# A change to a kernel

A Trainium2 kernel in raw Bass. Each change is traced through the code before it is run; then its result is given, and at the end why.

## The inputs

From the reference program:

~~~python
D_MODEL = 1024
BATCH = 1
SEQ = 512
DEPTH = 1
DEC_BATCH = 1
DEC_SEQ = 1024
PAST_LEN = 128
H_RET = 8
DK_RET = 64
DV_RET = 64
RET_CHUNK = 128
H_MLA = 4
MLA_Q_RANK = 256
MLA_KV_RANK = 128
MLA_NOPE = 128
MLA_ROPE = 64
MLA_V = 128
Q_BLOCK = 128
ROPE_BASE = 10000.0
D_MIX = H_RET * DV_RET + H_MLA * MLA_V
D_IN = 2 * H_RET * DK_RET + 2 * H_RET * DV_RET + MLA_Q_RANK + MLA_KV_RANK + MLA_ROPE
N_GROUPS = 4
EXPERTS_PER_GROUP = 8
N_EXPERTS = N_GROUPS * EXPERTS_PER_GROUP
TOP_K = 2
D_EXPERT = 512
MOE_BLOCK = 128
EPS = 1e-6
kernel_name = 'hymba_retnet_mla_hmoe_encoder'
_drawn_inputs = setup_inputs
def setup_inputs(seed: int = 0) -> dict:
    key = jax.random.key(seed)
    ks = jax.random.split(key, 20)
    f32 = jnp.float32
    nrm = lambda k, shape, scale: jax.random.normal(k, shape, f32) * scale
    base_decay = -(5.0 + jnp.arange(H_RET, dtype=f32)) * math.log(2.0)
    return {
        'x_prompt': nrm(ks[0], (BATCH, SEQ, D_MODEL), 1.0),
        'x_sample': nrm(ks[1], (DEC_BATCH, DEC_SEQ, D_MODEL), 1.0),
        'g_mix': 1.0 + nrm(ks[2], (DEPTH, D_MODEL), 0.01),
        'w_in': nrm(ks[3], (DEPTH, D_MODEL, D_IN), D_MODEL ** -0.5),
        'ret_log_decay': base_decay[None, None, :] + nrm(ks[4], (DEPTH, 2, H_RET), 0.1),
        'ret_gn_g': 1.0 + nrm(ks[5], (DEPTH, H_RET * DV_RET), 0.01),
        'mla_q_norm_g': 1.0 + nrm(ks[6], (DEPTH, MLA_Q_RANK), 0.01),
        'w_q_up': nrm(ks[7], (DEPTH, MLA_Q_RANK, H_MLA * (MLA_NOPE + MLA_ROPE)), MLA_Q_RANK ** -0.5),
        'mla_kv_norm_g': 1.0 + nrm(ks[8], (DEPTH, MLA_KV_RANK), 0.01),
        'w_kv_up': nrm(ks[9], (DEPTH, MLA_KV_RANK, H_MLA * (MLA_NOPE + MLA_V)), MLA_KV_RANK ** -0.5),
        'w_out': nrm(ks[10], (DEPTH, D_MIX, D_MODEL), D_MIX ** -0.5),
        'g_ffn': 1.0 + nrm(ks[11], (DEPTH, D_MODEL), 0.01),
        'w_router_group': nrm(ks[12], (DEPTH, D_MODEL, N_GROUPS), D_MODEL ** -0.5),
        'w_router_expert': nrm(ks[13], (DEPTH, D_MODEL, N_EXPERTS), D_MODEL ** -0.5),
        'w_exp_gate': nrm(ks[14], (DEPTH, N_EXPERTS, D_MODEL, D_EXPERT), D_MODEL ** -0.5),
        'w_exp_up': nrm(ks[15], (DEPTH, N_EXPERTS, D_MODEL, D_EXPERT), D_MODEL ** -0.5),
        'w_exp_down': nrm(ks[16], (DEPTH, N_EXPERTS, D_EXPERT, D_MODEL), D_EXPERT ** -0.5),
        'g_final': 1.0 + nrm(ks[17], (D_MODEL,), 0.01),
    }
def setup_inputs(seed=0):
    import zlib
    import numpy as np
    out = dict(_drawn_inputs(seed))
    spreads = {}
    factors = {'g_mix': 3.03,
     'ret_gn_g': 5.763,
     'mla_q_norm_g': 8.0,
     'mla_kv_norm_g': 7.256,
     'g_ffn': 3.097,
     'g_final': 5.744}
    for name, (base, spread) in spreads.items():
        noise = np.random.default_rng([zlib.crc32(name.encode()), seed]).standard_normal(out[name].shape)
        drawn = base * np.exp(spread * noise) if base else spread * noise
        out[name] = __import__('jax').numpy.asarray(drawn.astype(out[name].dtype))
    for name, factor in factors.items():
        out[name] = (out[name] * factor).astype(out[name].dtype)
    return out
~~~

## The kernel

This version passes the check below. Parts that the changes do not touch are left out, as marked.

~~~python
from contextlib import ExitStack
import numpy as np
import concourse.bass as bass
from concourse import mybir
F32 = mybir.dt.float32
F32R = mybir.dt.float32r
BF16 = mybir.dt.bfloat16
I32 = mybir.dt.int32
U32 = mybir.dt.uint32
ALU = mybir.AluOpType
ACT = mybir.ActivationFunctionType
AX = mybir.AxisListType
# ... lines 13 to 16 left out
TILES = 12
TOK = TILES * P
HR, DR = 8, 64
# ... lines 20 to 25 left out
M_KT, M_V, M_CT = 0, 512, 1024
M_W = 1536
# ... lines 28 to 30 left out
        self.eng, self.sem, self.per, self.base, self.n = eng, sem, per, 0, 0
# ... lines 32 to 44 left out
    for half in (0, 1):
        body(0, half, False)
    with eng.Fori(1, tiles // 2 - 1) as r:
        for half in (0, 1):
            body(r, half, False)
    for half in (0, 1):
# ... lines 51 to 64 left out
def phase_sem(nc, sems, name):
    sems.append(nc.alloc_semaphore(name))
    return sems[-1]
SPACE_WORDS = 36504
class Space:
    KEYS, WORK, Q_HI, Q_LO, VALUES = 0, 8192, 12288, 17920, 14336
    ST, PARTS, TABS, KV, TURNED_HI, TURNED_LO = 14336, 18944, 19968, 23040, 25088, 29184
    ROPE, IDENT, ABSORB, SMALL = 33280, 34816, 34944, 36480
    def __init__(self, nc, base, shared, acc):
        self.nc, self.base, self.shared, self.acc = nc, base, shared, acc
        self.absorb, self.ident = self.words("absorb", Space.ABSORB, W_VT), self.words("ident", Space.IDENT, P)
        self.rope = self.words("rope", Space.ROPE, TILES * 2 * DR).rearrange("p (t a d) -> p t a d", t=TILES, a=2)
    def words(self, name, first, count, dt=F32):
        return self.nc.alloc_sbuf_tensor_at(name, [P, count], dt, offset=self.base + 4 * first)[:, :]
    def rounded(self, name, first, count):
        return self.words(name, first, count, F32R)
    def bank(self, i, count=1):
        return self.acc[:, 512 * i:512 * (i + count)]
def phase_project(nc, block, sems, space, lat, x_all, x_turned_all, w_in, g_mix, g_q, g_kv, rope, ident_d, log_decay, gn_g, dist_d, index_d, span_d,
                  mid, mixT, w_cat):
    shared, absorb, ident = space.shared, space.absorb, space.ident
    with ExitStack() as ctx:
        def sem(name):
            return phase_sem(nc, sems, "a_" + name)
        words, rounded = space.words, space.rounded
# ... lines 90 to 93 left out
        w_lo = [rounded("a_w_lo2", Space.KEYS + 4096, 4096), rounded("a_w_lo1", Space.KEYS, 4096), shared[:, 3 * KD * 512:4 * KD * 512]]
        w_lo = [half.rearrange("p (k n) -> p k n", k=KD) for half in w_lo]
        x_row, x_turned = words("a_x_row", Space.WORK, D), words("a_x_turned", Space.WORK + D, D)
        xT_hi = rounded("a_xT_hi", Space.WORK + 2 * D, 2 * D).rearrange("p (a n) -> p a n", a=2)
        xT_lo = rounded("a_xT_lo", Space.Q_HI, 2 * D).rearrange("p (a n) -> p a n", a=2)
        st = [absorb[:, t * 512:(t + 1) * 512] for t in range(3)]
        st += [words(f"a_st{t}", Space.ST + t * 512, 512) for t in range(N - 3)]
        st = [state.rearrange("p (h d) -> p h d", h=HR) for state in st]
        part1, part2 = words("a_part1", Space.PARTS, 512), words("a_part2", Space.PARTS + 512, 512)
        tok = words("a_tok", Space.TABS, 1024).rearrange("p (h a d) -> p h a d", h=HR, a=2)
        wqT = words("a_wqT", Space.TABS + 1024, 1024).rearrange("p (h i) -> p h i", h=HR)
        dmat = words("a_dmat", Space.TABS + 2048, 1024).rearrange("p (a b i) -> p a b i", a=2, b=HR // 2)
        kv = words("a_kv", Space.KV, 2048).rearrange("p (a n) -> p a n", a=2)
        qd, qs = (words(("a_qd", "a_qs")[i], Space.TURNED_HI + 1024 * i, 1024).rearrange("p (h i) -> p h i", h=HR) for i in range(2))
        late = [words(f"a_late{i}", Space.TURNED_HI + 2048 + 512 * i, 512) for i in range(4)]
        late += [words(f"a_late{4 + i}", Space.TURNED_LO + 2048 + 512 * i, 512) for i in range(2)]
        c_tok, ct = (words(("a_c_tok", "a_ct")[i], Space.TURNED_LO + 512 * i, 512) for i in range(2))
        gn_row, gq_row = words("a_gn_row", Space.TURNED_LO + 1024, RW), words("a_gq_row", Space.TURNED_LO + 1536, QRANK)
        gkv_row = words("a_gkv_row", Space.TURNED_LO + 1792, KVRANK)
        rope_sb = space.rope
        small = Map(words("a_small", Space.TURNED_LO + 3072, 1024), 0)
# ... lines 115 to 124 left out
        stage = late
        gate = late[0:2]
        sc = words("a_sc", Space.TURNED_HI + 3072, 1024).rearrange("p (a b i) -> p a b i", a=2, b=HR // 2)
# ... lines 128 to 134 left out
        bank = [space.bank(i) for i in range(8)]
# ... lines 136 to 141 left out
        def piece(m):
            g, k = m // KD, m % KD
            c0, w = COLS[g]
            return k, slice(c0, c0 + w), w_hi[:, SLOT[g], k, 0:w], w_lo[SLOT[g]][:, k, 0:w], stage[m % NST][:, 0:w]
# ... lines 146 to 151 left out
        s_pk, s_turn, s_krot, s_kw, s_kt, s_ktev = (sem(n) for n in ("pk", "turn", "krot", "kw", "kt", "ktev"))
# ... lines 153 to 157 left out
        s_ps, s_sc, s_o, s_osq, s_var, s_ort, s_rs, s_nrm = (
            sem(n) for n in ("ps", "sc", "o", "osq", "var", "ort", "rs", "nrm"))
        s_ret, s_rt, s_rtev = sem("ret"), sem("rt"), sem("rtev")
        s_pc, s_csq, s_croot, s_cinv, s_crs, s_kr, s_krr, s_ctok, s_ct, s_ctev = (
            sem(n) for n in ("pc", "csq", "croot", "cinv", "crs", "kr", "krr", "ctok", "ct", "ctev"))
        s_cst = lat.s_cst
# ... lines 164 to 179 left out
        s_rst = lat.s_rst
        @block.sync
        def _(sp):
# ... lines 183 to 196 left out
            def keep_kv(t):
                sp.wait_ge(s_ktev, t + 1)
                sp.wait_ge(s_vc, t + 1)
                sp.dma_start(mid[t][:, 0:1024], kv[:, t % 2, :]).then_inc(s_kvst[t % 2], 16)
            def load_kv(t):
# ... lines 202 to 206 left out
                sp.dma_start(kv[:, t % 2, :], mid[t][:, 0:1024]).then_inc(s_kv[t % 2], 16)
# ... lines 208 to 220 left out
                    load_row(n + 1)
                load_x(n + 2)
                keep_kv(n - 1)
            keep_kv(N - 1)
            load_kv(0)
            load_kv(1)
            for t in range(N):
                if t == 4:
                    sp.wait_ge(s_o, 3)
                    sp.dma_start(absorb, w_cat[:, 0:W_VT]).then_inc(lat.s_absorb, 16)
                if t + 2 < N:
                    load_x(N + t + 2)
                    if t:
                        load_kv(t + 1)
                elif t + 1 < N:
                    load_kv(t + 1)
# ... lines 237 to 243 stand in the diff
        @block.gpsimd
        def _(pool):
            nc.gpsimd.memset(eps[:], EPS).then_inc(s_eps, 1)
            pool.dma_start(rope_sb[:].rearrange("p t a d -> p t (a d)"),
                           rope.rearrange("t p a d -> p t (a d)")).then_inc(s_tabs, 16)
            pool.dma_start(dist, dist_d).then_inc(s_tabs, 16)
            pool.dma_start(spans, span_d).then_inc(s_tabs, 16)
            pool.dma_start(index[:], index_d).then_inc(s_tabs, 16)
            pool.dma_start(rate[:].rearrange("p a h -> p (a h)"),
                           log_decay.rearrange("a h -> (a h)").partition_broadcast(P)).then_inc(s_tabs, 16)
            for a in range(2):
                pool.dma_start(rate2[a * DR:(a + 1) * DR, :], log_decay[a].partition_broadcast(DR)).then_inc(s_tabs, 16)
            pool.dma_start(gq_row[:], g_q.partition_broadcast(P)).then_inc(s_tabs, 16)
            pool.dma_start(gkv_row[:], g_kv.partition_broadcast(P)).then_inc(s_tabs, 16)
            pool.dma_start(gn_row[:], gn_g.partition_broadcast(P)).then_inc(s_tabs, 16)
            w_v = w_in.rearrange("(p k) n -> p k n", k=KD)
# ... lines 260 to 280 left out
            lat.lower_tile(pool, 0)
            keep(N - 2)
            for t in range(1, 4):
                lat.lower_tile(pool, t)
            finish(N - 1)
            lat.lower_tile(pool, 4)
# ... lines 287 to 301 left out
        def _(pe):
# ... lines 303 to 380 left out
            def turn_latent(t):
# ... lines 382 to 385 left out
                ins.then_inc(s_ct, 1)
# ... lines 387 to 437 left out
        def _(act):
# ... lines 439 to 543 left out
            def take_latent(t):
                act.wait_ge(s_ct, t + 1)
                if t:
                    act.wait_ge(s_cst, 16 * t)
                nc.scalar.copy(ct[:], pT[:]).then_inc(s_ctev, 1)
# ... lines 549 to 576 left out
            for t in range(N):
# ... lines 578 to 580 left out
                    for m in range(G * KD, (G + 1) * KD):
                        split_w(m)
                if t >= 2:
                    take_turned(t - 2)
                latent_norm(t)
                take_queries(t, 0)
                if t:
                    square_out(t - 1)
                if t + 1 < N:
                    hi_of_x(N + t + 1)
                if t:
                    root_out(t - 1)
                take_queries(t, 1)
                if t == N - 1:
                    lat.upper_absorb(act)
                take_gate(t)
                take_latent(t)
# ... lines 598 to 604 stand in the diff
        def _(dve):
            def lo_of_x(n):
                dve.wait_ge(s_hi, n + 1)
                nc.vector.tensor_tensor(xT_lo[:, n % 2, :], x_turned, xT_hi[:, n % 2, :].bitcast(F32),
                                        ALU.subtract).then_inc(s_lo, 1)
            def split_w(m):
                k, _, hi, lo, raw = piece(m)
                dve.wait_ge(s_whi, m + 1)
                nc.vector.scalar_tensor_tensor(out=lo, in0=raw, scalar=g_col[:, k:k + 1], in1=hi.bitcast(F32),
                                               op0=ALU.mult, op1=ALU.subtract).then_inc(s_wlo, 1)
            def invert(t):
                one = slice(t, t + 1)
                dve.wait_ge(s_root, t + 1)
                nc.vector.reciprocal(rstd[:, one], root[:, one]).then_inc(s_rstd, 1)
            def center(t):
                v3 = kv[:, t % 2, 512:1024].rearrange("p (h d) -> p h d", h=HR)
                dve.wait_ge(s_vev, t + 1)
# ... lines 622 to 627 left out
            def rotate(n, src):
                t = n % N
                cos, sin = (rope_sb[:, t, a, :].unsqueeze(1).broadcast_to([P, HR, DR]) for a in range(2))
                x3, a3, b3 = (y.rearrange("p (h d) -> p h d", h=HR) for y in (src, part1[:], part2[:]))
                one = rstd[:, t:t + 1]
                dve.wait_ge(s_tabs, 160)
                dve.wait_ge(s_rstd, t + 1)
                nc.vector.scalar_tensor_tensor(out=a3, in0=x3, scalar=one, in1=cos, op0=ALU.mult, op1=ALU.mult)
                nc.vector.scalar_tensor_tensor(out=b3[:, :, 0:HW], in0=x3[:, :, HW:DR], scalar=one,
                                               in1=sin[:, :, 0:HW], op0=ALU.mult, op1=ALU.mult)
                nc.vector.scalar_tensor_tensor(out=b3[:, :, HW:DR], in0=x3[:, :, 0:HW], scalar=one,
                                               in1=sin[:, :, HW:DR], op0=ALU.mult, op1=ALU.mult).then_inc(s_turn, 1)
                dve.wait_ge(s_turn, n + 1)
                if n < N:
                    return nc.vector.tensor_tensor(k_tok, part1[:], part2[:], ALU.add)
                a4, b4 = (y.unsqueeze(2).broadcast_to([P, HR, 2, DR]) for y in (a3, b3))
                return nc.vector.tensor_tensor(tok[:], a4, b4, ALU.add)
            def turn_keys(t):
# ... lines 646 to 651 left out
                rotate(t, pK[t % 2][:]).then_inc(s_krot, 1)
# ... lines 653 to 695 left out
            def turn_queries(t):
# ... lines 697 to 704 left out
                rotate(N + t, pQ[:]).then_inc(s_qrot, 1)
# ... lines 706 to 722 left out
            def latent(t):
                dve.wait_ge(s_croot, t + 1)
                if t:
                    dve.wait_ge(s_ctok, t)
                    dve.wait_ge(s_ct, t)
# ... lines 728 to 821 left out
            lat.lower_absorb(dve)
            decayed(N - 1, 1)
            lat.lower_rest(dve)
            spread(N - 1)
            normalise(N - 1)
        return turn_last, take_last, bank_of_turned, bank_of_outputs
OUT_HI = ((15, 18), (16, 19), (11, 3), (0, 1), (2, 4), (14, 17), (26, 27), (10, 30))
OUT_LO = ((21, 24), (22, 25), (13, 8), (5, 6), (7, 9), (20, 23), (29, 28), (12, 31))
def out_piece(shared, table, k, c):
    first = table[k][c] * 512
    return shared[:, first:first + 512]
SCALE = float(NOPE + ROPE) ** -0.5
class Latent:
    def __init__(self, nc, space, mid, w_cat, sem):
        self.nc, self.mid, self.w_cat = nc, mid, w_cat
        shared, words, rounded = space.shared, space.words, space.rounded
        self.absorb, self.w_raw = space.absorb, words("c_w_raw", Space.WORK, W_CAT - W_VT)
        self.w_hi, self.w_lo = shared[:, 0:W_CAT], shared[:, W_CAT:2 * W_CAT]
# ... lines 840 to 857 stand in the diff
    def upper_rest(self, act):
        act.wait_ge(self.s_w, 16)
        self.nc.scalar.copy(self.w_hi[:, W_VT:W_QR], self.w_raw[:, 0:512])
        self.nc.scalar.activation(self.w_hi[:, W_QR:W_CAT], self.w_raw[:, 512:1024], ACT.Copy,
                                  scale=SCALE).then_inc(self.s_whi, 1)
    def lower_absorb(self, dve):
        dve.wait_ge(self.s_whi, 1)
        self.nc.vector.tensor_tensor(self.w_lo[:, 0:W_VT], self.absorb, self.w_hi[:, 0:W_VT].bitcast(F32),
                                     ALU.subtract).then_inc(self.s_wlo, 1)
    def lower_rest(self, dve):
        self.nc.vector.memset(self.key_lo[DR:P, 1, :].bitcast(F32), 0.0).then_inc(self.s_zero, 1)
        dve.wait_ge(self.s_whi, 2)
        self.nc.vector.tensor_tensor(self.w_lo[:, W_VT:W_QR], self.w_raw[:, 0:512],
                                     self.w_hi[:, W_VT:W_QR].bitcast(F32), ALU.subtract)
        self.nc.vector.scalar_tensor_tensor(out=self.w_lo[:, W_QR:W_CAT], in0=self.w_raw[:, 512:1024], scalar=SCALE,
# ... lines 873 to 887 stand in the diff
                                     ALU.subtract)
        self.nc.gpsimd.tensor_tensor(self.key_lo[0:DR, 1, cols], x3[0:DR, 3, :],
                                     self.key_hi[0:DR, 1, cols].bitcast(F32), ALU.subtract).then_inc(self.s_clo, 1)
def phase_latent(nc, block, sems, space, lat, w_out, mixT, turn_last, take_last, bank_of_turned, bank_of_outputs):
    with ExitStack() as ctx:
        def sem(name):
            return phase_sem(nc, sems, "c_" + name)
        shared, words, rounded = space.shared, space.words, space.rounded
        ident = space.ident
        angles = space.rope
        work = words("c_work", Space.WORK, 4096)
        w_hi, w_lo, absorb, w_raw = lat.w_hi, lat.w_lo, lat.absorb, lat.w_raw
        m_hi, m_lo = shared[:, 5120:6144], shared[:, 6144:7168]
        cq_hi, cq_lo, key_hi, key_lo = lat.cq_hi, lat.cq_lo, lat.key_hi, lat.key_lo
        v_hi, v_lo = (rounded(("c_v_hi", "c_v_lo")[i], Space.VALUES + TOK * i, TOK).rearrange("p (t d) -> p t d", t=TILES) for i in range(2))
        q_hi, q_lo = (rounded(name, first, 2048).rearrange("p (g s) -> p g s", g=4)
                      for name, first in (("c_q_hi", Space.Q_HI), ("c_q_lo", Space.Q_LO)))
        qr = [shared[:, 13312:16384].rearrange("p (h s) -> p h s", h=2),
              rounded("c_qr", Space.TABS, 2 * TOK).rearrange("p (h s) -> p h s", h=2)]
        pT3_hi, pT3_lo = (rounded(name, first, 4096).rearrange("p (k s) -> p k s", k=8)
                          for name, first in (("c_pT_hi", Space.TURNED_HI), ("c_pT_lo", Space.TURNED_LO)))
        rot_flat = words("c_rot", Space.KV, 2048)
        rot = rot_flat.rearrange("p (a t h d) -> p a t h d", a=2, t=2, h=HM)
        oT = [words("c_oT0", Space.KEYS + 4 * TOK + 1536, 512), words("c_oT1", Space.VALUES + 2 * TOK, 512)]
        nmax, total, share = (words(name, Space.SMALL + 8 * i, 2) for i, name in enumerate(("c_nmax", "c_total", "c_share")))
# ... lines 913 to 916 left out
        ps = [space.bank(0, 2), space.bank(2, 2)]
        pt, pz, po = space.bank(4, 2), space.bank(6), space.bank(7)
        side = [ps[0][:, 512:1024], ps[1][:, 512:1024]]
        s_oraw = [sem(f"oraw{i}") for i in range(2)]
        s_ohi, s_olo = sem("ohi"), sem("olo")
        s_whi, s_wlo, s_clo, s_zero = lat.s_whi, lat.s_wlo, lat.s_clo, lat.s_zero
        s_m, s_mhi, s_mlo = sem("m"), sem("mhi"), sem("mlo")
        s_v, s_vhi, s_vlo = sem("v"), sem("vhi"), sem("vlo")
        s_q, s_qhi, s_qlo = sem("q"), sem("qhi"), sem("qlo")
        s_r, s_turn, s_rot, s_rhi, s_rlo = sem("r"), sem("turn"), sem("rot"), sem("rhi"), sem("rlo")
        s_a, s_aev = sem("a"), sem("aev")
# ... lines 928 to 935 left out
        halves = [SEQS[s][1] // 4 for s, _, _, _ in units]
        done = [sum(halves[:u]) for u in range(NU + 1)]
        def banks(u):
            return [0, 1] if halves[u] == 2 else [u % 2]
        def bank_free(u, i):
            for v in range(u - 1, -1, -1):
                if banks(u)[i] in banks(v):
                    return done[v] + banks(v).index(banks(u)[i]) + 1
            return 0
        weighed = [sum(2 if s else 1 for s, _, _ in groups[:g]) for g in range(NG_ + 1)]
        def slot(g, i):
            return 4 * (g % 2) if g < HM else 4 * i
        def slot_read(g):
            return weighed[g - 1] if 2 <= g < HM else weighed[g] if g >= HM else 0
        def q_bank(g):
            return ps[g // 2][:, (g % 2) * 512:(g % 2 + 1) * 512] if g < HM else side[g - HM] if g < HM + 2 else pz[:]
# ... lines 952 to 962 stand in the diff
                if i < 2:
                    sp.wait_ge(s_rot, 6)
                    sp.wait_ge(s_a, 12)
                else:
                    sp.wait_ge(s_olo, i - 1)
                first = RW + i * P if i < HM else (i - HM) * P
                sp.dma_start(o_raw[i % 2], w_out[first:first + P, :]).then_inc(s_oraw[i % 2], 16)
            def keep_out(g):
                _, h, b = groups[g]
# ... lines 972 to 978 stand in the diff
            load_out(0)
            load_out(1)
            keep_out(2)
            load_out(2)
            keep_out(3)
            keep_out(4)
            load_out(3)
            keep_out(5)
            keep_out(6)
            load_out(4)
            keep_out(7)
            keep_out(8)
            load_out(5)
            load_out(6)
            keep_out(9)
            load_out(7)
# ... lines 995 to 999 left out
        def _(pool):
            for t in range(5, TILES):
                lat.lower_tile(pool, t)
            pool.wait_ge(lat.s_rst, 16 * TILES)
        @block.tensor
        def _(pe):
            def values(i):
                b, low = i // 2, i % 2
                pe.wait_ge(s_clo, 4 * b + 4)
                if i == 2:
                    pe.wait_ge(s_aev, 11)
                elif i == 3 or i == 5:
                    pe.wait_ge(s_vhi, b + 1)
                elif i == 4:
                    pe.wait_ge(s_vlo, 2)
                src = key_lo if low else key_hi
                for j in range(4):
                    c0 = (4 * b + j) * P
                    ins = pe.transpose(v_bank(i)[:, j * P:(j + 1) * P], src[:, 0, c0:c0 + P].bitcast(F32), ident[:])
                ins.then_inc(s_v, 1)
            def queries(g):
                _, h, b = groups[g]
                pe.wait_ge(s_mlo, h // 2 + 1)
# ... lines 1023 to 1028 stand in the diff
                    pe.wait_ge(s_aev, 2 + 2 * g)
                elif g >= 6:
                    pe.wait_ge(s_flo, g - 5)
                cols = slice(b * 512, (b + 1) * 512)
                for k in range(2):
                    c0 = (2 * h + k) * P
                    ins = three_passes(pe, q_bank(g), m_hi[:, c0:c0 + P], m_lo[:, c0:c0 + P], cq_hi[:, k, cols],
                                       cq_lo[:, k, cols], k == 0, k == 1)
                ins.then_inc(s_q, 1)
# ... lines 1038 to 1050 stand in the diff
                        c0 = W_QR + k * 256
                        ins = three_passes(pe, r_bank(n)[:, j * 256:(j + 1) * 256], cq_hi[:, k, cols],
                                           cq_lo[:, k, cols], w_hi[:, c0:c0 + 256], w_lo[:, c0:c0 + 256],
                                           k == 0, k == 1)
                ins.then_inc(s_r, 1)
            def turn(n):
                pe.wait_ge(s_rlo, n + 1)
# ... lines 1058 to 1066 stand in the diff
                    for i in range(2):
                        for j in range(2):
                            c0 = (2 * i + j) * P
                            ins = pe.transpose(turned(n, half)[:, c0:c0 + P], rot[:, n % 2, j, 2 * half + i, :], ident[:])
                    ins.then_inc(s_a, 1)
            def fold(h, c):
                pe.wait_ge(s_olo, h + 1)
                if h == 0 and c == 0:
                    pe.wait_ge(s_vlo, 3)
                elif h == 3 and c == 1:
                    pe.wait_ge(s_flo, 7)
                else:
                    pe.wait_ge(s_qlo, 2 * h + c + 6)
                rows = slice(W_VT + h * P, W_VT + (h + 1) * P)
                cols = slice(c * 512, (c + 1) * 512)
                three_passes(pe, pz[:], w_hi[:, rows], w_lo[:, rows], w_hi[:, cols], w_lo[:, cols],
                             True, True).then_inc(s_f, 1)
            def scores(u):
                s, h, b, j = units[u]
                g = u // 4
# ... lines 1087 to 1094 stand in the diff
                for c in range(tiles // 4):
                    out = ps[u % 2][:, c * 512:(c + 1) * 512]
                    k = slice(first * P + c * 512, first * P + (c + 1) * 512)
                    three_passes(pe, out, q_hi[:, g % 4, q], q_lo[:, g % 4, q], key_hi[:, 0, k], key_lo[:, 0, k],
                                 True, False)
                    pe.matmul(out, qr[h // 2][:, h % 2, qcols], key_hi[:, 1, k], start=False, stop=False)
                    ins = pe.matmul(out, qr[h // 2][:, h % 2, qcols], key_lo[:, 1, k], start=False, stop=True)
                ins.then_inc(s_s, 1)
            def transposes(u, part):
                pe.wait_ge(s_pn, u + 1)
                for i, c in list(enumerate(banks(u)))[part]:
                    if bank_free(u, i):
                        pe.wait_ge(s_plo, bank_free(u, i))
                    else:
                        pe.wait_ge(s_aev, 4)
                    for k in range(4):
                        ins = pe.transpose(pt[:, c * 512 + k * P:c * 512 + (k + 1) * P],
                                           pn_sb[u % 2][:, (4 * i + k) * P:(4 * i + k + 1) * P], ident[:])
                    ins.then_inc(s_pt, 1)
            def weigh(g, part):
# ... lines 1115 to 1120 left out
                else:
                    pe.wait_ge(s_turn, 1)
                pe.wait_ge(s_vlo, 1 if s == 0 else 3)
                for k in range(4 * part, 4 * part + 4):
                    ins = three_passes(pe, po[:], v_hi[:, first + k, :], v_lo[:, first + k, :],
                                       pT3_hi[:, at + k, :], pT3_lo[:, at + k, :], k == 0, k == tiles - 1)
                ins.then_inc(s_o, 1)
            def weigh_last(pair):
# ... lines 1129 to 1132 left out
                for k in range(tiles):
                    ins = three_passes(pe, po[:, cols], v_hi[:, first + k, :], v_lo[:, first + k, :],
                                       pT3_hi[:, k, cols], pT3_lo[:, k, cols], k == 0, k == tiles - 1)
                ins.then_inc(s_o, 1)
            def prepare(u):
                if u in (0, 1):
                    rotary(u + 2)
                elif u in (3, 5, 7, 9):
                    turn((u + 1) // 2)
                elif u in (4, 6):
                    rotary(u // 2 + 2)
# ... lines 1144 to 1147 left out
            def aside(u):
                if u % 4 == 0 and 20 <= u <= 40:
                    queries(u // 4 + 1)
                elif u % 4 == 1 and 21 <= u <= 41:
                    fold((u - 17) // 8, (u - 17) // 4 % 2)
                elif u == 16:
                    fold(0, 0)
                elif u == 44:
                    fold(3, 1)
            pe.wait_ge(s_wlo, 1)
            for h in range(HM):
                for k in range(2):
                    c0, n0 = (2 * h + k) * P, W_QN + h * 256 + k * P
                    keys = slice(W_KT + h * P, W_KT + (h + 1) * P)
                    ins = three_passes(pe, pt[:, c0:c0 + P], w_hi[:, n0:n0 + P], w_lo[:, n0:n0 + P],
                                       w_hi[:, keys], w_lo[:, keys], True, True)
# ... lines 1164 to 1174 stand in the diff
            queries(3)
            turn(0)
            turn(1)
            scores(0)
            scores(1)
            for u in range(NU):
                if u + 2 < NU:
                    scores(u + 2)
                if u % 4 == 0:
                    aside(u)
                if u > 4 * HM and u % 4 == 0:
                    weigh(u // 4 - 1, 0)
                prepare(u)
                transposes(u, slice(0, 1))
                if u > 4 * HM and u % 4 == 0:
                    aside(u + 1)
# ... lines 1191 to 1198 left out
        def _(act):
# ... lines 1200 to 1203 left out
            def take_values(b):
                act.wait_ge(s_v, 2 * b + 1)
                nc.scalar.copy(v_hi[:, 4 * b:4 * b + 4, :].rearrange("p t d -> p (t d)"),
                               v_bank(2 * b)[:]).then_inc(s_vhi, 1)
# ... lines 1208 to 1212 left out
            def rot_hi(n):
                act.wait_ge(s_rot, n + 1)
                x = rot[:, n % 2, :, :, DR:2 * DR].rearrange("p t h d -> p (t h) d")
                nc.scalar.copy(rot[:, n % 2, :, :, 0:DR].rearrange("p t h d -> p (t h) d").bitcast(F32R),
                               x).then_inc(s_rhi, 1)
            def take_turned(n):
                for half in range(2):
                    act.wait_ge(s_a, 2 * n + half + 1)
                    nc.scalar.copy(qr[half][:, :, 2 * n * P:2 * (n + 1) * P],
                                   turned(n, half).rearrange("p (h i) -> p h i", h=2)).then_inc(s_aev, 1)
# ... lines 1223 to 1237 left out
            def take_fold(h, c):
                act.wait_ge(s_f, 2 * h + c + 1)
                act.wait_ge(s_rot, 6)
                act.wait_ge(s_s, (0, 0, 24, 32)[h])
                nc.scalar.copy(out_piece(shared, OUT_HI, HM + h, c), pz[:]).then_inc(s_fhi, 1)
            def expo(u):
# ... lines 1244 to 1250 left out
                nc.scalar.activation(p_sb[u % 2][:, 0:S], ps[u % 2][:, 0:S], ACT.Exp, bias=nmax[:, one],
# ... lines 1252 to 1262 left out
            def take_out(g):
# ... lines 1264 to 1266 left out
                nc.scalar.copy(oT[g % 2], po[:]).then_inc(s_oev, 1)
            def prepare(u):
                if u == 0:
                    split_tile(8)
                elif u == 1:
                    split_tile(9)
                    rot_hi(2)
                elif u == 2:
                    split_tile(10)
                elif u == 3:
                    take_turned(2)
                    rot_hi(3)
                elif u == 4:
                    split_tile(11)
                elif u == 5:
                    take_turned(3)
                    rot_hi(4)
                elif u == 7:
                    take_turned(4)
                    rot_hi(5)
# ... lines 1287 to 1295 left out
                    split_mix(2)
            def between(u):
                if u in (20, 28, 36):
                    split_out(u // 8 - 1)
                elif u in (40, 44):
                    split_mix(u // 4 - 10)
            def aside(u):
                if u % 4 == 0 and 20 <= u <= 40:
                    take_queries(u // 4 + 1)
                elif u % 4 == 1 and 21 <= u <= 41:
                    take_fold((u - 17) // 8, (u - 17) // 4 % 2)
                elif u == 16:
                    take_fold(0, 0)
                elif u == 44:
                    take_fold(3, 1)
            def split_tile(t):
# ... lines 1312 to 1332 stand in the diff
                if u + 1 < NU:
                    expo(u + 1)
                if u % 4 == 0:
                    aside(u)
                take_hi(u, slice(0, 1))
                if u > 4 * HM and u % 4 == 0:
                    aside(u + 1)
                    between(u)
                if u >= 4 and u % 4 == 0:
                    take_out(u // 4 - 1)
                take_hi(u, slice(1, 2))
                prepare(u)
            split_mix(3)
            take_out(NG_ - 1)
        @block.vector
        def _(dve):
# ... lines 1349 to 1358 left out
            def take_queries(g):
                dve.wait_ge(s_qhi, g + 1)
                nc.vector.tensor_tensor(q_lo[:, g % 4, :], q_bank(g), q_hi[:, g % 4, :].bitcast(F32),
                                        ALU.subtract).then_inc(s_qlo, 1)
            def rotate(n):
                dve.wait_ge(s_r, n + 1)
                if n == 0:
                    dve.wait_ge(s_whi, 1)
                if n >= 2:
                    dve.wait_ge(s_a, 2 * n - 2)
                if n:
                    dve.wait_ge(s_rot, n)
                x4 = r_bank(n).rearrange("p (t h d) -> p t h d", t=2, h=HM)
                hw = DR // 2
                turn = angles[:, 2 * n:2 * n + 2]
                cos, sin = (turn[:, :, a, :].unsqueeze(2).broadcast_to([P, 2, HM, DR]) for a in range(2))
                nc.vector.tensor_tensor(part1, x4, cos, ALU.mult)
                nc.vector.tensor_tensor(part2[:, :, :, 0:hw], x4[:, :, :, hw:DR], sin[:, :, :, 0:hw], ALU.mult)
                nc.vector.tensor_tensor(part2[:, :, :, hw:DR], x4[:, :, :, 0:hw], sin[:, :, :, hw:DR],
                                        ALU.mult).then_inc(s_turn, 1)
                dve.wait_ge(s_turn, n + 1)
                nc.vector.tensor_tensor(rot[:, n % 2, :, :, DR:2 * DR], part1, part2, ALU.add).then_inc(s_rot, 1)
            def rot_lo(n):
                dve.wait_ge(s_rhi, n + 1)
                hi, lo = (rot[:, n % 2, :, :, a * DR:(a + 1) * DR] for a in range(2))
                nc.vector.tensor_tensor(lo, lo, hi, ALU.subtract).then_inc(s_rlo, 1)
# ... lines 1385 to 1394 left out
            def take_fold(h, c):
                dve.wait_ge(s_fhi, 2 * h + c + 1)
                nc.vector.tensor_tensor(out_piece(shared, OUT_LO, HM + h, c), pz[:],
                                        out_piece(shared, OUT_HI, HM + h, c).bitcast(F32), ALU.subtract).then_inc(s_flo, 1)
            def peak(u):
                S = SEQS[units[u][0]][1] * P
                dve.wait_ge(s_s, u + 1)
                nc.vector.tensor_reduce(nmax[:, u % 2:u % 2 + 1], ps[u % 2][:, 0:S], AX.X, ALU.max,
# ... lines 1403 to 1413 left out
            def take_lo(u):
                j = u % 4
                if u == 4:
                    dve.wait_ge(lat.s_rst, 16 * TILES)
# ... lines 1418 to 1431 left out
            def prepare(u):
                if u == 1:
                    rotate(2)
                elif u == 2:
                    rot_lo(2)
                elif u == 3:
                    rotate(3)
                elif u == 4:
                    rot_lo(3)
                elif u == 5:
                    rotate(4)
                elif u == 6:
                    rot_lo(4)
                elif u == 7:
                    rotate(5)
                elif u == 8:
                    rot_lo(5)
                elif u in (10, 11):
                    take_queries(u - 6)
                elif u in (13, 15):
                    take_values(u // 2 - 5)
                elif u % 4 == 0 and 20 <= u <= 40:
                    take_queries(u // 4 + 1)
                if u % 4 == 0 and 16 <= u <= 44:
                    take_fold((u - 16) // 8, (u - 16) // 4 % 2)
                if u == 14:
                    split_out(0)
            take_m(0)
# ... lines 1460 to 1472 stand in the diff
            for u in range(NU):
                normalize(u)
                if u:
                    take_lo(u - 1)
                if u + 2 < NU:
                    peak(u + 2)
                prepare(u)
            split_mix(2)
            take_lo(NU - 1)
            split_mix(3)
NE, NG, EPG = 32, 4, 8
FE = 512
ROWS = TILES * P
MORE = 2 * ROWS // (P + 1)
AHEAD = 5
EARLY = 3
# ... lines 1489 to 1495 left out
class Map:
    def __init__(self, arena, start):
        self.arena, self.next = arena, start
    def at(self, shape, dt, offset):
# ... lines 1500 to 1502 left out
        words = count * (2 if dt == BF16 else 4) // 4
        view = self.arena[0:shape[0], offset // 4:offset // 4 + words]
# ... lines 1505 to 1518 left out
class Experts:
    def __init__(self, shared, split, plain, even_lo, odd_gate, odd_rest, x_late, sem):
# ... lines 1521 to 1537 left out
        self.late, self.mid = ([sb([P, 2], I32) for _ in range(2)] for _ in range(2))
# ... lines 1539 to 1563 left out
def phase_mix(nc, block, sems, shared, split, plain, acc, ex, mixT, x_all, g_ffn, w_rg, w_re, ident_d, route_d, blocks_d, x_mid,
              h_rows, table, s_tick, s_tock, w_exp):
    with ExitStack() as ctx:
        def sem(name):
            return phase_sem(nc, sems, "d_" + name)
# ... lines 1569 to 1581 left out
        before, ones = route[:, 2 * NE:2 * NE + P], route[:, 2 * NE + P:]
# ... lines 1583 to 1605 left out
        po = [acc[:, 1024 * i:1024 * (i + 1)] for i in range(2)]
# ... lines 1607 to 1610 left out
        s_mhi, s_mlo, s_po, s_x2, s_sq, s_root, s_rstd, s_h = (
            sem(n) for n in ("mhi", "mlo", "po", "x2", "sq", "root", "rstd", "h"))
# ... lines 1613 to 1694 left out
        def _(pe):
            def project(t, half, b, ks):
# ... lines 1697 to 1699 left out
                for k in ks:
                    rows = slice(k * P, (k + 1) * P)
                    ins = three_passes(pe, po[half][:, b * 512:(b + 1) * 512], mT_hi[:, half, rows],
# ... lines 1703 to 1785 left out
        def _(dve):
# ... lines 1787 to 1837 left out
            def tile(r, half, last):
# ... lines 1839 to 1843 left out
                nc.vector.tensor_tensor(x2[:, half, :], po[half], xr[:, half, :], ALU.add).then_inc(s_x2, 1)
# ... lines 1845 to 1904 left out
def phase_experts(nc, block, sems, split, plain, acc, ex, w_exp, h_rows, table, s_tick, x_mid, g_final, out, s_normed, count_blocks,
                  enter_last, entered):
    KF = FE // P
    with ExitStack() as ctx:
        def sem(name):
            return phase_sem(nc, sems, "e_" + name)
        ident, w_hi, w_lo, raw = ex.ident, ex.w_hi, ex.w_lo, ex.raw
        lists, late, mid, code, xg, y_sb, gate = ex.lists, ex.late, ex.mid, ex.code, ex.xg, ex.y_sb, ex.gate
# ... lines 1913 to 1918 left out
        py, px = acc[:, 0:1024], acc[:, 2048:3072]
# ... lines 1920 to 1934 left out
        diag, both = h_sb[:, 0:P], h_sb[:, P:2 * P]
# ... lines 1936 to 1997 left out
        def _(pool):
# ... lines 1999 to 2024 left out
            for n in range(NE - 4):
# ... lines 2026 to 2030 left out
                if n + 2 >= NE - 4:
                    nc.gpsimd.tensor_copy(mid[half], lists[:, n + 2, :]).then_inc(s_coded, 1)
# ... lines 2033 to 2044 left out
            def take_list(r, half):
# ... lines 2046 to 2050 left out
                nc.gpsimd.tensor_copy(code[half], mid[half][:, 0:1])
                nc.gpsimd.tensor_copy(gate[half], mid[half][:, 1:2].bitcast(F32)).then_inc(s_copied, 1)
                pool.wait_ge(s_copied, n + 1)
            last = last_pair(pool)
            with pool.Fori(NE // 2 - 2, last) as r:
                for half in range(2):
# ... lines 2057 to 2066 left out
                    nc.gpsimd.tensor_copy(mid[half], late[half][:]).then_inc(s_coded, 1)
# ... lines 2068 to 2337 left out
def build(nc, d, out):
    def scratch(name, shape, dt=F32):
        return nc.dram_tensor("s_" + name, shape, dt, kind="Internal").ap()
    mid = scratch("mid", (TILES, P, M_W))
# ... lines 2342 to 2345 left out
    with ExitStack() as ctx:
        s_tick, s_tock = (ctx.enter_context(nc.semaphore(n)) for n in ("tick", "tock"))
        shared_base = (nc.sbuf_base + 31) // 32 * 32
        shared = ctx.enter_context(nc.sbuf_tensor("shared", [P, SHARED_WORDS], F32R))
        with ExitStack() as first:
            sems = phase_sems(nc, first)
            base = (nc.sbuf_base + 31) // 32 * 32
            first.enter_context(nc.sbuf_tensor("space", [P, SPACE_WORDS + 16], F32))
            space = Space(nc, base, shared, first.enter_context(nc.psum_tensor("pa", [P, 4096], F32)))
            lat = Latent(nc, space, mid, d["w_cat"], lambda name: phase_sem(nc, sems, "c_" + name))
            block = first.enter_context(nc.Block())
            rest = phase_project(nc, block, sems, space, lat, d["x"], d["x_turned"], d["w_in"], d["g_mix"], d["g_q"], d["g_kv"], d["rope"],
                                 d["ident"], d["log_decay"], d["gn_g"], d["dist"], d["index"], d["spans"], mid, mixT,
                                 d["w_cat"])
            phase_latent(nc, block, sems, space, lat, d["w_out"], mixT, *rest)
# ... lines 2361 to 2371 left out
        acc = ctx.enter_context(nc.psum_tensor("acc", [P, 4096], F32))
# ... lines 2373 to 2396 left out
~~~

## The check

Each version is built for the chip and then run in the instruction-level simulator with its race detector on. The run must end, and the outputs must be finite and agree with the reference within bounds. A version can fail by a data race, a semaphore race, a deadlock, NaN or inf, wrong values, a read of memory that it has not written, or a refusal by the build. The simulator fills memory that was never written with NaN and refuses most reads of bytes that still belong to an earlier tile. The race detector takes semaphore waits and drains, with what follows from them, as order. Queue order serves between TensorE's matmuls and transposes, except in the row-tile case below; on another engine it does not order a compute instruction's write after an earlier compute instruction's read, whatever the distance. It also counts as data races, when nothing orders them, two engines on one PSUM bank and 32-partition quadrant, reads included; two matmuls from different row tiles of one tiling mode into one bank and quadrant; and two Pool instructions in which different Q7 cores both read or both write the same 16 partitions, the cores being counted from each operand's start partition. A wait on an engine's compute instruction covers its earlier compute instructions. Most reads of SBUF or PSUM bytes last written under another tensor's name are refused, padding included.

## Change 1, to the kernel above

~~~diff
--- before.py
+++ after.py
@@ -237,7 +237,7 @@
                 else:
                     sp.wait_ge(s_pq, N)
                     lat.load_weights(sp)
-                    for i in range(3):
+                    for i in range(4):
                         lat.load_tile(sp, i)
                 sp.wait_ge(s_ctev, t + 1)
                 sp.dma_start(mid[t][:, M_CT:M_CT + 512], ct[:]).then_inc(s_cst, 16)
@@ -598,7 +598,8 @@
             lat.upper_tile(act, 0)
             take_turned(N - 2)
             lat.upper_rest(act)
-            lat.upper_tile(act, 1)
+            for t in range(1, 4):
+                lat.upper_tile(act, t)
             square_out(N - 1)
             root_out(N - 1)
         @block.vector
@@ -840,18 +841,21 @@
         self.cq_hi, self.cq_lo = (shared[:, n:n + 2 * TOK].rearrange("p (k s) -> p k s", k=2) for n in (7168, 10240))
         self.key_hi, self.key_lo = (rounded(("c_key_hi", "c_key_lo")[i], Space.KEYS + 2 * TOK * i, 2 * TOK).rearrange("p (k s) -> p k s", k=2)
                                     for i in range(2))
-        self.stage = [words(f"c_late{i}", Space.KEYS + 4 * TOK + 512 * i, 512) for i in range(3)]
+        self.stage = [words(f"c_late{i}", Space.KEYS + 4 * TOK + 512 * i, 512) for i in range(4)]
         self.s_absorb, self.s_w, self.s_whi, self.s_wlo = sem("absorb"), sem("w"), sem("whi"), sem("wlo")
-        self.s_ct = [sem(f"ct{i}") for i in range(3)]
+        self.s_ct = [sem(f"ct{i}") for i in range(4)]
         self.s_chi, self.s_clo, self.s_zero = sem("chi"), sem("clo"), sem("zero")
         self.s_cst, self.s_rst = sem("cst"), sem("rst")
     def load_weights(self, sp):
         sp.dma_start(self.w_raw, self.w_cat[:, W_VT:W_CAT]).then_inc(self.s_w, 16)
+    def staged(self, t):
+        return (t, 1) if t < 4 else ((t - 4) % 3, 2 + (t - 4) // 3)
     def load_tile(self, sp, t):
+        i = self.staged(t)[0]
         sp.wait_ge(self.s_cst, 16 * (t + 1))
-        if t >= 3:
-            sp.wait_ge(self.s_clo, t - 2)
-        sp.dma_start(self.stage[t % 3], self.mid[t][:, M_CT:M_CT + 512]).then_inc(self.s_ct[t % 3], 16)
+        if t >= 4:
+            sp.wait_ge(self.s_clo, t - 3 if t < 7 else t - 2)
+        sp.dma_start(self.stage[i], self.mid[t][:, M_CT:M_CT + 512]).then_inc(self.s_ct[i], 16)
     def upper_absorb(self, act):
         act.wait_ge(self.s_absorb, 16)
         self.nc.scalar.copy(self.w_hi[:, 0:W_VT], self.absorb).then_inc(self.s_whi, 1)
@@ -873,15 +877,16 @@
                                             in1=self.w_hi[:, W_QR:W_CAT].bitcast(F32), op0=ALU.mult,
                                             op1=ALU.subtract).then_inc(self.s_wlo, 1)
     def upper_tile(self, act, t):
-        act.wait_ge(self.s_ct[t % 3], 16 * (t // 3 + 1))
+        i, times = self.staged(t)
+        act.wait_ge(self.s_ct[i], 16 * times)
         cols = slice(t * P, (t + 1) * P)
-        x3 = self.stage[t % 3].rearrange("p (k i) -> p k i", k=4)
+        x3 = self.stage[i].rearrange("p (k i) -> p k i", k=4)
         self.nc.scalar.copy(self.cq_hi[:, :, cols], x3[:, 0:2, :])
         self.nc.scalar.copy(self.key_hi[:, :, cols], x3[:, 2:4, :]).then_inc(self.s_chi, 1)
     def lower_tile(self, pool, t):
         pool.wait_ge(self.s_chi, t + 1)
         cols = slice(t * P, (t + 1) * P)
-        x3 = self.stage[t % 3].rearrange("p (k i) -> p k i", k=4)
+        x3 = self.stage[self.staged(t)[0]].rearrange("p (k i) -> p k i", k=4)
         self.nc.gpsimd.tensor_tensor(self.cq_lo[:, :, cols], x3[:, 0:2, :], self.cq_hi[:, :, cols].bitcast(F32),
                                      ALU.subtract)
         self.nc.gpsimd.tensor_tensor(self.key_lo[:, 0, cols], x3[:, 2, :], self.key_hi[:, 0, cols].bitcast(F32),
@@ -952,11 +957,11 @@
         def v_bank(i):
             return side[0] if i == 1 else pz
         def r_bank(n):
-            return (po[:], pz[:], side[0], side[1], side[0], side[1])[n]
+            return (po[:], ps[1][:, 0:512], side[0], side[1], side[0], side[1])[n]
         def turned(n, half):
-            if n < 2:
+            if n == 0:
                 return pt[:, half * 512:(half + 1) * 512]
-            return pz[:] if half == 0 else side[n % 2]
+            return pz[:] if half == 0 else side[n % 2 if n > 1 else 0]
         @block.sync
         def _(sp):
             def load_out(i):
@@ -972,7 +977,7 @@
                 sp.wait_ge(s_oev, g + 1)
                 sp.dma_start(mixT.rearrange("t p (e i) -> e p t i", e=8)[4 + h][:, 4 * b:4 * b + 4, :],
                              oT[g % 2].rearrange("p (t i) -> p t i", t=4)).then_inc(s_ost[g % 2], 16)
-            for t in range(3, TILES):
+            for t in range(4, TILES):
                 lat.load_tile(sp, t)
             keep_out(0)
             keep_out(1)
@@ -1023,6 +1028,8 @@
                 pe.wait_ge(s_clo, 4 * b + 4)
                 if g == 1:
                     pe.wait_ge(s_vlo, 1)
+                elif g == 2:
+                    pe.wait_ge(s_rot, 2)
                 elif g == 3:
                     bank_of_outputs(pe)
                 elif g in (4, 5):
@@ -1038,13 +1045,12 @@
             def rotary(n):
                 pe.wait_ge(s_wlo, 2)
                 pe.wait_ge(s_clo, 2 * n + 2)
-                if n == 1:
-                    pe.wait_ge(s_vhi, 1)
-                elif 2 <= n < 4:
+                if 2 <= n < 4:
                     pe.wait_ge(s_qlo, 2 * n - 2)
-                else:
-                    if n:
-                        pe.wait_ge(s_aev, 2 * n - 2)
+                if n == 2:
+                    pe.wait_ge(s_aev, 4)
+                elif n >= 4:
+                    pe.wait_ge(s_aev, 2 * n - 2)
                 for j in range(2):
                     for k in range(2):
                         cols = slice((2 * n + j) * P, (2 * n + j + 1) * P)
@@ -1058,9 +1064,10 @@
                 if n == 0:
                     pe.wait_ge(s_mlo, 2)
                 elif n == 1:
-                    pe.wait_ge(s_aev, 2)
+                    pe.wait_ge(s_vhi, 1)
+                    pe.wait_ge(s_qlo, 2)
                 elif n == 2:
-                    pe.wait_ge(s_turn, 2)
+                    pe.wait_ge(s_aev, 3)
                 else:
                     pe.wait_ge(s_aev, 2 * n - 1)
                 for half in range(2):
@@ -1087,8 +1094,8 @@
                 first, tiles = SEQS[s]
                 if u >= 2:
                     pe.wait_ge(s_exp, u - 1)
-                pe.wait_ge(s_qlo, g + 2 if u == 17 else g + 1)
-                pe.wait_ge(s_aev, 4 if s == 0 else 12)
+                pe.wait_ge(s_qlo, g + 2 if u == 17 else 3 if u == 1 else g + 1)
+                pe.wait_ge(s_aev, 2 * (j // 2) + h // 2 + 1 if s == 0 else 12)
                 pe.wait_ge(s_clo, first + tiles)
                 pe.wait_ge(s_zero, 1)
                 q, qcols = slice(j * P, (j + 1) * P), slice(b * 512 + j * P, b * 512 + (j + 1) * P)
@@ -1164,11 +1171,11 @@
                 if h % 2 == 1:
                     ins.then_inc(s_m, 1)
             rotary(0)
+            rotary(1)
             bank_of_turned(pe)
             values(0)
             values(1)
             queries(0)
-            rotary(1)
             queries(1)
             turn_last(pe)
             queries(2)
@@ -1312,21 +1319,19 @@
                 lat.upper_tile(act, t)
             take_m(0)
             take_m(1)
-            split_tile(2)
-            split_tile(3)
+            split_tile(4)
             take_values(0)
+            rot_hi(0)
             take_queries(0)
-            rot_hi(0)
+            split_tile(5)
             take_queries(1)
             take_last(act)
+            rot_hi(1)
             take_queries(2)
+            split_tile(6)
             take_queries(3)
-            rot_hi(1)
-            split_tile(4)
-            split_tile(5)
             take_turned(0)
             take_turned(1)
-            split_tile(6)
             split_tile(7)
             expo(0)
             for u in range(NU):
@@ -1460,13 +1465,13 @@
             take_m(1)
             rotate(0)
             take_values(0)
+            rotate(1)
             take_queries(0)
             rot_lo(0)
             take_queries(1)
-            rotate(1)
+            rot_lo(1)
             take_queries(2)
             take_queries(3)
-            rot_lo(1)
             dve.wait_ge(lat.s_cst, 16 * TILES)
             peak(0)
             peak(1)
~~~

### Trace

1. Hunks in order:
   - SP at t=N-1 loads latent tiles 0-3 instead of 0-2.
   - ACT runs `upper_tile` 1-3 before `square_out(N-1)`.
   - `Latent` gets a fourth stage, a fourth `s_ct` and `staged`, with new `s_clo` waits in `load_tile`.
   - `r_bank(1)` moves from pz to the first half of ps[1]; `turned(1, ·)` moves from pt to pz and side[0].
   - The latent-phase loads start at 4.
   - `queries(2)` waits `s_rot` 2.
   - `rotary` waits are rearranged.
   - `turn(1)` and `turn(2)` waits change.
   - `scores` waits change (`s_qlo` 3 at u=1, a finer `s_aev`).
   - PE issues `rotary(1)` right after `rotary(0)`.
   - The ACT and DVE preludes are reordered.

2. Stage space. Stage 3 sits at words 6144+1536=7680 to 8192. In the projection that is the end of `a_w_lo2` (4096-8192), the same tensor that stages 0-2 replace, behind the same `sp.wait_ge(s_pq, N)`. Later it is `c_oT0`, also at 7680. Is the old name read or overwritten too soon? Only tile 3 uses stage 3, and Pool's last read raises `s_clo` to 4. `values(0)` on PE waits `s_clo` 4, `weigh` follows on PE, and ACT writes oT[0] after PE's output. oT is fully copied before its store. Closed.

3. `staged`: t=0..3 gives (t,1); 4,5,6 gives slots 0,1,2 with times 2; 7,8,9 gives times 3; 10,11 gives slots 0,1 with times 4. Waits: tile 4 needs clo 1 (tile 0 lowered), tile 6 needs 3 (tile 2), tile 7 needs 5 (tile 4), tile 11 needs 9 (tile 8). Each names the previous tenant of the slot, and Pool's `s_chi` wait brings ACT's read with it. `s_ct` reaches 16*times with one DMA in flight per semaphore. No count is off.

4. Earlier ACT writes. `upper_tile(3)` writes cq_hi columns 7552-7680 and 9088-9216 and key_hi in KEYS. Tiles 0 and 1 already wrote the same weight slots (4096-8192, 8192-12288). Tiles 4-6 stay below 10240 in cq_hi. Pool's cq_lo for tile 4 reaches 12288, but Pool's order around `finish(N-1)` is unchanged. Does ACT's delay before `square_out(N-1)` close a cycle? `upper_tile` 1-3 wait only DMAs that SP issues at t=11 before its `s_ctev` wait, with `s_cst` 64 long since reachable. Closed.

5. Bank map: ps[0] = 0,1; ps[1] = 2,3; pt = 4,5; pz = 6; po = 7; side = 1,3. PE now does rotary(0)→7, rotary(1)→2, values(0)→6, values(1)→1, queries(0)→0, queries(1)→1, turn_last, queries(2)→2, queries(3)→3, turn(0)→4,5, turn(1)→6,1, scores(0)→0, scores(1)→2.

6. Does rotary(1) enter bank 2 while the projection still reads it? The waits are `s_wlo` 2 and `s_clo` 4. The first follows `decayed(N-1, 1)` on DVE; the second follows ACT's `upper_tile(3)`, hence `take_turned(N-2)`, `take_gate` and `take_latent`. What remains is `square_out`/`root_out(N-1)` on ACT and `spread`/`normalise(N-1)` on DVE, which touch the last retention output. Its bank assignment and `bank_of_outputs` are left out. The printed lines put `bank_of_outputs(pe)` at g==3, bank 3, while the old `queries(2)` entered bank 2 with no wait for `take_last`. That points to bank 3 for the output and `turn_last`. Not fully closed, but no printed line shows a conflict.

7. Bank 2 afterwards: `queries(2)` waits `s_rot` 2, raised by `rotate(1)`'s final add after its PSUM reads on DVE. `scores(1)` waits `s_qlo` 3, so ACT and DVE have finished with queries(2). Bank 0 for scores(0) waits `s_qlo` 1. Ordered.

8. turn(1) in pz: values(0) is read by ACT (`s_vhi` 1) and possibly DVE, whose `take_values(0)` precedes take_queries(1), covered by `s_qlo` 2. In bank 1, queries(1) is finished by `s_qlo` 2. turn(2) in pz: `s_aev` 3 is `take_turned(1)` half 0; its bank 1 held rotary(2), read before `s_rlo` 3. rotary(2) in bank 1 waits `s_aev` 4, that is turn(1) half 1. rotary(3) in bank 3 waits `s_qlo` 4. rotary(4) keeps `s_aev` 6. turn(0) in pt keeps `s_mlo` 2; the first `transposes` wait `s_aev` 4. All hold.

9. `s_aev` in scores: `take_turned(n)` half a raises it to 2n+a+1. Unit (h,j) needs n=j//2, a=h//2, hence 2*(j//2)+h//2+1: u=0 gives 1, u=2 gives 3, h=3 j=3 gives 4. Columns 2n·128 to 2(n+1)·128 contain tile j. Meanwhile ACT may write other columns of qr, which are disjoint bytes. From u=16 the wait is 12, unchanged.

10. `rotate(1)` now sits before DVE's take_queries(0). It waits `s_r` 2 and `s_rot` 1, so part1/part2 are free of `rotate(0)`'s add. It writes rot[:, 1], KV words 1024-2047, last held by kv of tile 11; `s_r` 2 covers PE's earlier reads, and in the old order it likewise did not wait for `turn_last`. rot[:, 0] and rot[:, 1] remain separate until n=2, which waits `s_a` 2.

11. Deadlock test. ACT split_tile(4) needs load_tile(4): clo 1, available. take_values(0), rot_hi(0) (`s_rot` 1) and take_queries(0) follow; split_tile(5) needs clo 2. take_queries(1) needs PE queries(1), which needs `s_vlo` 1 from DVE after rotate(0). take_last needs turn_last, which rests on the retention tail already queued ahead. rot_hi(1) needs `s_rot` 2, before DVE's take_queries(0). split_tile(6) needs clo 3. split_tile(7) needs clo 5: Pool lower_tile(4), after `finish(N-1)` and chi 5, which split_tile(4) has raised. DVE rot_lo(1) waits rot_hi(1), itself not behind any later DVE step: queries(2) on PE needs only `s_rot` 2. No cycle.

12. Operands: Pool touches only SBUF, and new matmul outputs fit single banks (512 fp32), which agrees with the Trainium skill's PSUM page. That page also makes reuse a bank-level question, which steps 6-8 applied.

13. Weighing: no certain fault appears. The riskiest new access is rotary(1) into bank 2; `s_wlo` 2 and `s_clo` 4 before it, with `s_rot` 2 in `queries(2)` after it, close what is printed. The forecast is a pass, with the unseen projection bank map as the remaining doubt.

Verdict before the run: it passes the check (chance of passing: 77 in 100).

### Result

The version passed the check. It also gave the right result on a Trainium2 chip.

## Why change 1 passed

A near version failed with a data race:

~~~text
PsumBankConflict: PSUM bank conflict (core 0): PE WRITE(pa) and the earlier DVE READ(pa) both use PSUM bank 2, partitions 0-31, and nothing orders them: the earlier instruction is DVE instruction #474 and engine PE is only synchronized with DVE instructions through #473.
Prior Instruction I-7603 : DVE TensorTensor wait:S[c_qhi]>=3 out=[dt.float32r@c_q_lo_5062_set+1024:[[2048, 128], [1, 512]]] in=[dt.float32@pa_set+1024:[[4096, 128], [1, 512]], dt.float32@c_q_hi_5061_set+1024:[[2048, 128], [1, 512]]] op=AluOpType.subtract  update:S[c_qlo]++1
[cut]
~~~

From that version to this one:

~~~diff
--- before.py
+++ after.py
@@ -1095,5 +1095,5 @@
                 if u >= 2:
                     pe.wait_ge(s_exp, u - 1)
-                pe.wait_ge(s_qlo, g + 2 if u == 17 else g + 1)
+                pe.wait_ge(s_qlo, g + 2 if u == 17 else 3 if u == 1 else g + 1)
                 pe.wait_ge(s_aev, 2 * (j // 2) + h // 2 + 1 if s == 0 else 12)
                 pe.wait_ge(s_clo, first + tiles)
~~~

PSUM bank 2, the first half of `ps[1]`, is the place that could most easily have broken. `queries(2)` writes it, and ACT and then DVE evacuate it, DVE's `take_queries` raising `s_qlo` to 3. `scores(1)` then writes the same bank.

Before the change, DVE ran `rot_lo(1)` after `take_queries(2)` and `take_queries(3)`. The wait for `s_rlo` 2 in `turn(1)`, earlier on PE than `scores(1)`, therefore covered the DVE read. The change moves `rot_lo(1)` ahead of `take_queries(2)`, so that cover is lost. With `g + 1` at u=1 only `s_qlo` 1 is awaited, and the `s_aev` wait is 1, which says nothing about `take_queries(2)`.

The near version shows this. DVE #474 carries `wait:S[c_qhi]>=3` and reads bank 2, while PE is synchronised through #473, likely `rot_lo(1)`. The message does not name the PE write; it is likely `scores(1)`. The line `3 if u == 1` makes `scores(1)` wait for that read itself.

The rule that two engines must not use one bank and quadrant unordered comes from the message and the stated check. The Trainium skill's PSUM page also calls such a collision a hardware error. The near version on a chip: not run.

The trace in hindsight. The forecast was right. Step 7 decided it: "`scores(1)` waits `s_qlo` 3, so ACT and DVE have finished with queries(2)". It did not notice that moving `rot_lo(1)` had removed the older cover, and step 13 ranked `rotary(1)` as the riskiest access instead.

Step 4, "Pool's cq_lo for tile 4 reaches 12288": its second part runs from 10240+1536+512 = 12288 to 12416. Step 11, "queries(2) on PE needs only `s_rot` 2": it also waits `s_mlo` and `s_clo` 4, and no cycle follows.

Step 6 rested on left-out bank assignments and an inference. The pass settles, for the simulator run, that rotary(1)'s entry into bank 2 raised no conflict; the chip run gave the right result.

To carry over. When instructions on an evacuating engine are reordered, check each later PSUM bank reuse that was covered only by a wait on an instruction that used to follow the read. Here `rot_lo(1)` moved ahead of `take_queries(2)`, so `scores(1)` needed its own `s_qlo` count.
